# A change to a kernel

A Trainium2 kernel in raw Bass. Each change is traced through the code before it is run; then its result is given, and at the end why.

## The inputs

From the reference program:

~~~python
D_MODEL = 1024
BATCH = 1
SEQ = 512
DEPTH = 1
HEAD_DIM = 64
SB_WIDTH = D_MODEL // 2
N_HEADS_SB = SB_WIDTH // HEAD_DIM
DSA_WIDTH = D_MODEL // 2
N_HEADS_DSA = DSA_WIDTH // HEAD_DIM
KV_DIM = HEAD_DIM
IDX_HEADS = 8
IDX_DIM = 64
INDEX_TOPK_MAX = 256
BLOCK_Q = 128
REL_BUCKETS = 32
REL_MAX_DIST = 128
N_EXPERTS = 16
N_GROUPS = 4
EXPERTS_PER_GROUP = N_EXPERTS // N_GROUPS
TOP_K = 2
D_EXPERT = D_MODEL // 2
N_MOD = 6
EPS = 1e-6
IN_SIZES = [SB_WIDTH, SB_WIDTH, SB_WIDTH,
            DSA_WIDTH, KV_DIM, KV_DIM,
            IDX_HEADS * IDX_DIM, IDX_DIM, IDX_HEADS,
            D_MODEL, D_MODEL]
N_IN = int(sum(IN_SIZES))
IN_OFFSETS = [int(o) for o in np.cumsum(IN_SIZES)[:-1]]
kernel_name = "hybrid_stickbreak_dsa_grouped_moe_adaln"
_drawn_inputs = setup_inputs
def setup_inputs(seed: int = 0) -> dict:
    key = jax.random.key(seed)
    ks = jax.random.split(key, 20)
    f32 = jnp.float32
    nrm = lambda k, shape, s: jax.random.normal(k, shape, f32) * s
    return {
        "x": nrm(ks[0], (BATCH, SEQ, D_MODEL), 1.0),
        "c": nrm(ks[1], (BATCH, D_MODEL), 1.0),
        "w_ada": nrm(ks[2], (DEPTH, D_MODEL, N_MOD * D_MODEL), 0.5 * D_MODEL ** -0.5),
        "b_ada": nrm(ks[3], (DEPTH, N_MOD * D_MODEL), 0.02),
        "norm1_g": 1.0 + nrm(ks[4], (DEPTH, D_MODEL), 0.02),
        "w_in": nrm(ks[5], (DEPTH, D_MODEL, N_IN), D_MODEL ** -0.5),
        "q_norm_g": 1.0 + nrm(ks[6], (DEPTH, HEAD_DIM), 0.02),
        "k_norm_g": 1.0 + nrm(ks[7], (DEPTH, KV_DIM), 0.02),
        "rel_bias": nrm(ks[8], (REL_BUCKETS, N_HEADS_DSA), 0.5),
        "w_o_a": nrm(ks[9], (DEPTH, SB_WIDTH, D_MODEL), SB_WIDTH ** -0.5),
        "w_o_b": nrm(ks[10], (DEPTH, DSA_WIDTH, D_MODEL), DSA_WIDTH ** -0.5),
        "w_out": nrm(ks[11], (DEPTH, D_MODEL, D_MODEL), D_MODEL ** -0.5),
        "norm2_g": 1.0 + nrm(ks[12], (DEPTH, D_MODEL), 0.02),
        "router_w": nrm(ks[13], (D_MODEL, N_EXPERTS), D_MODEL ** -0.5),
        "router_b": nrm(ks[14], (N_EXPERTS,), 0.01),
        "w_gate": nrm(ks[15], (DEPTH, N_EXPERTS, D_MODEL, D_EXPERT), D_MODEL ** -0.5),
        "w_up": nrm(ks[16], (DEPTH, N_EXPERTS, D_MODEL, D_EXPERT), D_MODEL ** -0.5),
        "w_down": nrm(ks[17], (DEPTH, N_EXPERTS, D_EXPERT, D_MODEL), D_EXPERT ** -0.5),
    }
def setup_inputs(seed=0):
    import zlib
    import numpy as np
    out = dict(_drawn_inputs(seed))
    spreads = {}
    factors = {'norm1_g': 5.329,
     'q_norm_g': 8.0,
     'k_norm_g': 8.0,
     'rel_bias': 3.441,
     'norm2_g': 3.106,
     'router_b': 3.045}
    for name, (base, spread) in spreads.items():
        noise = np.random.default_rng([zlib.crc32(name.encode()), seed]).standard_normal(out[name].shape)
        drawn = base * np.exp(spread * noise) if base else spread * noise
        out[name] = __import__('jax').numpy.asarray(drawn.astype(out[name].dtype))
    for name, factor in factors.items():
        out[name] = (out[name] * factor).astype(out[name].dtype)
    return out
~~~

## The kernel

This version passes the check below. Parts that the changes do not touch are left out, as marked.

~~~python
from contextlib import ExitStack
import numpy as np
import concourse.bass as bass
from concourse import mybir
F32 = mybir.dt.float32
F32R = mybir.dt.float32r
BF16 = mybir.dt.bfloat16
I32 = mybir.dt.int32
ALU = mybir.AluOpType
ACT = mybir.ActivationFunctionType
AX = mybir.AxisListType
P = 128
D = 1024
S = 512
KD = D // P
NT = S // P
DH = 64
HEADS = 8
HW = HEADS * DH
# ... lines 20 to 24 left out
EPS = 1e-6
BUCKETS = 32
BUCKET_DIST = 128
BIAS_LEN = 640
# ... lines 29 to 34 left out
C_QA, C_KA, C_VA, C_QB = 0, HW, 2 * HW, 3 * HW
C_KVB = 4 * HW
C_QI = C_KVB + 2 * DH
C_KI = C_QI + HW
C_WI = C_KI + DH
C_GA = C_WI + HEADS
KVW = 2 * DH + HEADS
C_GB = C_GA + D
RAW = 4
SPL = 3
CH = 2048
EC = 6
E_RAW = 6
E_SPL = 4
# ... lines 49 to 56 left out
def hybrid_layer(nc, x, c, w_ada, b_ada, norm1_g, w_in, q_norm_g, k_norm_g, rel_bias, w_o_a, w_o_b,
                 w_out, norm2_g, router_w, router_b, w_gate, w_up, w_down, onehot, out):
    mod_d = nc.dram_tensor("mod_scratch", [2, 1, 2 * D], F32, kind="Internal").ap()
    bias_d = nc.dram_tensor("bias_scratch", [HEADS, BIAS_LEN], F32, kind="Internal").ap()
    BASE = 16640
# ... lines 62 to 68 stand in the diff
    act_lo = at("act_lo", [KD, S], F32R, 96)
    g_a = at("gate_a", [KD, S], F32, 16)
    g_b = at("gate_b", [KD, S], F32, 64)
    h2_hi = act_hi[:, :, :].rearrange("p k s -> p (k s)").rearrange("p (t d) -> p t d", t=NT)
    h2_lo = act_lo[:, :, :].rearrange("p k s -> p (k s)").rearrange("p (t d) -> p t d", t=NT)
    xres = at("xres", [NT, D], F32, 112)
# ... lines 75 to 84 left out
    va = at("va", [NT, HW], F32, 160)
    kiT = at("kiT", [S], F32, 168)
    kbT = at("kbT", [S], F32, 170)
    vb = at("vb", [NT, P], F32, 172)
    oh_sb = at("oh_sb", [BIAS_LEN], F32, 128)
# ... lines 90 to 100 stand in the diff
    ab = [at(f"ab{i}", [2, S - P * i], F32, 187 + (0, 4, 7, 9)[i]) for i in range(NT)]
    rel = at("relu_tmp", [2, S], F32, 197)
    lrow = [at(f"lrow{i}", [2, S], F32, 182 + 4 * i) for i in range(2)]
# ... lines 104 to 136 left out
    def tiny(name, shape, dt=F32):
        kb = small[0]
        n = int(np.prod(shape)) * (2 if dt == BF16 else 4)
        small[0] = kb + (n + 31) // 32 * 32 / 1024
        return at(name, shape, dt, kb)
    ident = tiny("ident", [P])
    ones = tiny("ones", [P])
    negones = tiny("negones", [P])
    negtri = tiny("negtri", [P])
    before = tiny("before", [P])
    identb = tiny("identb", [P], BF16)
    neg_ge = tiny("neg_ge", [P], BF16)
    neg_gt = tiny("neg_gt", [P], BF16)
# ... lines 150 to 155 stand in the diff
    epsc = tiny("epsc", [1])
    wi = tiny("wi", [NT, HEADS])
    st = tiny("st", [NT, 10])
# ... lines 159 to 167 left out
    with ExitStack() as ctx:
        psum = ctx.enter_context(nc.psum_tensor("ps", [P, 8, 512], F32))
        ps = [psum[:, i, :] for i in range(8)]
        zt = [psum[:, 0:2, :], psum[:, 2:4, :]]
        sd = psum[:, 5:7, :]
        def sem(name):
            return ctx.enter_context(nc.semaphore(name))
        wk = w_in[0].rearrange("(c k p) n -> c p k n", k=4, p=P)
        def cols(buf, n0, n1, nk=4):
            return buf[:, :].rearrange("p (k n) -> p k n", k=nk)[:, :, n0:n1]
        chunks = []
        def add_w(name, pieces, nk=4):
            chunks.append((name, nk, pieces))
        def add_in(name, col):
            for h in range(2):
# ... lines 183 to 203 stand in the diff
        wk8 = w_in[0].rearrange("(k p) n -> p k n", p=P)
        for g in range(8):
            add_w(f"g{g}", [(0, 256, wk8[:, :, C_GA + 256 * g:C_GA + 256 * g + 256])], 8)
# ... lines 207 to 215 left out
        N_RAW = len(chunks)
        first = {}
        for n, ch in enumerate(chunks):
# ... lines 219 to 244 stand in the diff
        pool_chain = sem("pool_chain")
        dve_chain = sem("dve_chain")
        act_chain = sem("act_chain")
        sc_ready = sem("sc_ready")
# ... lines 249 to 255 stand in the diff
        oa_ps, oa_hi, oa_sp = sem("oa_ps"), sem("oa_hi"), sem("oa_sp")
        side_ps, side_sb = sem("side_ps"), sem("side_sb")
        score_ok, score_cut = sem("score_ok"), sem("score_cut")
        mask_ready = sem("mask_ready")
        l_ps, l_sb, p_exp, p_norm, pT_ps, pT_sb = (
            sem(n) for n in ("l_ps", "l_sb", "p_exp", "p_norm", "pT_ps", "pT_sb"))
# ... lines 262 to 265 left out
        h2T_ps, h2T_sb, r_ps, r_exp, r_sel, pos_ps, route_ok = (
            sem(n) for n in ("h2T_ps", "h2T_sb", "router_ps", "router_exp", "route_sel", "pos_ps", "route_ok"))
        r_lg = sem("router_logits")
        sel_ready, hg_ps, hg_hi, hg_sp, g_ps, u_ps, silu_ok, hid_ok, hidT_ps, hidT_h, hidT_sp = (
            sem(n) for n in ("sel_ready", "hg_ps", "hg_hi", "hg_split", "gate_ps", "up_ps", "silu_ok", "hid_ok",
                             "hidT_ps", "hidT_hi", "hidT_split"))
        st_x1, idx_ok, y_sb, scat = sem("st_x1"), sem("slot_index"), sem("y_scaled"), sem("scattered")
# ... lines 273 to 279 stand in the diff
        SEGS += [("wo0", 0, False), ("wo1", 1, False)]
        seg_at = {name: n for n, (name, _, _) in enumerate(SEGS)}
        def seg_done(name, m):
            return 4 * seg_at[name] + m + 1
        def half_before(name):
            half = SEGS[seg_at[name]][1]
            return 4 * sum(1 for _, h, _ in SEGS[:seg_at[name]] if h == half)
        def bank(name, m):
            return ps[4 * SEGS[seg_at[name]][1] + m]
# ... lines 289 to 300 stand in the diff
        HP = HEADS // 2
        STEPS = [(hp, i) for hp in range(HP) for i in range(NT - 1, -1, -1)]
        def sp_tile(hp, i):
# ... lines 304 to 317 left out
        def _(sp):
            sp.dma_start(c_col[:, :], c[0].rearrange("(k p) -> p k", p=P),
                         allow_slow_non_contiguous=True).then_inc(ld_c, 16)
            def load(n):
                if raw_prev[n] is not None:
                    sp.wait_ge(chunk_split, raw_prev[n] + 1)
                name, nk, pieces = chunks[n]
# ... lines 325 to 335 stand in the diff
            dv = w_down[0].rearrange("e (c k p) d -> e c p k d", k=2, p=P)
            def load_e(z, r, src, nk, e, h):
                sp.dma_start(e_raw[r][:, :].rearrange("p (k n) -> p k n", k=nk),
                             src[bass.ds(e, 1), h].rearrange("a p k n -> (a p) k n")).then_inc(e_in[r], 16)
# ... lines 340 to 376 left out
        def _(pool):
            n_chain = [0]
            def link(ins):
                n_chain[0] += 1
                ins.then_inc(pool_chain, 1)
                pool.wait_ge(pool_chain, n_chain[0])
# ... lines 383 to 394 stand in the diff
            link(pool.memset(negones[:, :], -1.0))
            link(pool.memset(negtri[:, :], -1.0))
            tri(negtri, 0.0, ALU.is_ge, 0, 1, -1)
            link(pool.memset(before[:, :], 1.0))
            tri(before, 0.0, ALU.is_gt, 0, -1, 1)
            link(pool.memset(neg_ge[:, :], BIG_NEG))
# ... lines 401 to 407 stand in the diff
                      allow_small_or_imprecise_dtypes=True).then_inc(const_ready, 1)
            pool.dma_start(qkg[:, 0:DH], q_norm_g.partition_broadcast(P).rearrange("p a d -> p (a d)")).then_inc(ld_small, 16)
            pool.dma_start(qkg[:, DH:2 * DH], k_norm_g.partition_broadcast(P).rearrange("p a d -> p (a d)")).then_inc(ld_small, 16)
            pool.dma_start(rw[:, :, :], router_w.rearrange("(k p) e -> p k e", p=P)).then_inc(ld_small, 16)
            pool.dma_start(rb[:, :], router_b.partition_broadcast(P)).then_inc(ld_small, 16)
            pool.wait_ge(bias_sb, 1)
            pool.dma_start(bias_d, bv_sb[0:HEADS, :]).then_inc(st_bias, 16)
            def toep_load(half, signal):
# ... lines 416 to 424 stand in the diff
                    pool.wait_ge(evac[0], half_before("ada1") + 4)
                    pool.dma_start(mod_d[0], modrow[0:1, :]).then_inc(st_mod, 16)
            pool.wait_ge(evac[1], half_before("ada2") + 4)
            pool.dma_start(mod_d[1], modrow[0:1, :]).then_inc(st_mod, 16)
            for i in range(1, NT):
                pool.wait_ge(score_ok, HEADS * i)
                cut = score[(i - 1) % 2][:, P * i:P * i + P]
                pool.affine_select(out=cut, in_=cut, compare_op=ALU.is_ge, fill=FUTURE, base=0,
                                   pattern=[[-1, P]], channel_multiplier=1).then_inc(score_cut, 1)
# ... lines 434 to 470 left out
        def _(pe):
            def split_ready(n):
                pe.wait_ge(chunk_split, n + 1)
            def three(o, a, b, start, stop):
                pe.matmul(o, a[0], b[1], start=start, stop=False)
                pe.matmul(o, a[1], b[0], start=False, stop=False)
                return pe.matmul(o, a[0], b[0], start=False, stop=stop)
            def wpart(w, k, n0, n1):
                s_ = spl_slot[w]
                return (w_hi[s_][:, 512 * k + n0:512 * k + n1], w_lo[s_][:, 512 * k + n0:512 * k + n1])
            def seg(name, X, between=None):
                stationary = SEGS[seg_at[name]][2]
                if half_before(name):
                    pe.wait_ge(evac[SEGS[seg_at[name]][1]], half_before(name))
                raws = first[name]
                for ci, n in enumerate(raws):
                    split_ready(n)
                    if ci and between:
                        between()
                    for m in range(4):
                        for k in range(4):
                            kk = 4 * ci + k
                            go, end = ci == 0 and k == 0, ci == len(raws) - 1 and k == 3
                            xs = slice(0, S) if stationary else slice(P * m, P * m + P)
                            xx = tuple(part[:, kk, xs] for part in X)
                            if stationary:
                                last = three(bank(name, m)[:, :], wpart(w_of[n], k, P * m, P * m + P), xx, go, end)
                            else:
                                last = three(bank(name, m)[:, :], xx, wpart(w_of[n], k, 0, 512), go, end)
                        if ci == len(raws) - 1:
                            last.then_inc(seg_ready, 1)
                        elif m == 3:
                            last.then_inc(w_used, 1)
            def ada_seg(part):
                name = f"ada{part}"
                if half_before(name):
                    pe.wait_ge(evac[SEGS[seg_at[name]][1]], half_before(name))
                pe.wait_ge(chunk_split, first[name][-1] + 1)
# ... lines 509 to 552 stand in the diff
            seg("qi", H, lambda: ada_seg(2))
            def head(t, h, c0, c1):
                o = DH * (h % 2)
# ... lines 556 to 569 left out
            def suffix(m):
                hp, i = STEPS[m]
                pe.wait_ge(sp_ready, m + 1)
                for r in range(2):
# ... lines 574 to 577 left out
                    last = pe.matmul(zt[m % 2][:, r, 0:P], identb[:, :], neg_ge[:, :], start=False, stop=True,
                                     skip_group_check=True)
# ... lines 580 to 592 left out
            def side_task(kind, a, hp):
# ... lines 594 to 597 left out
                if kind == "idx":
                    for r in range(2):
                        last = pe.matmul(sd[:, r, 0:P * (a + 1)], head(qiT, 2 * hp + r, P * a, P * a + P),
                                         kiT[DH * r:DH * r + DH, 0:P * (a + 1)], start=True, stop=True,
                                         skip_group_check=True)
# ... lines 603 to 611 left out
            def gates_to(end):
                while n_fill[0] < min(end, 128):
                    t = n_fill[0]
                    n_fill[0] += 1
                    b, kk = t // 8, t % 8
                    n = first[f"g{b // 2}"][0]
                    s_ = spl_slot[w_of[n]]
# ... lines 619 to 775 left out
            def down(X, z0, z):
# ... lines 777 to 779 left out
                for h in range(2):
                    pe.wait_ge(e_split, z + h + 1)
                    s_ = (z0 + h) % E_SPL
# ... lines 783 to 838 left out
        def _(act):
            n_chain = [0]
            def link(ins):
                n_chain[0] += 1
                ins.then_inc(act_chain, 1)
                act.wait_ge(act_chain, n_chain[0])
            def high(n):
                w = w_of[n]
                act.wait_ge(raw_in[raw_slot[n]], fill[n])
                if spl_prev[w] is not None:
                    act.wait_ge(*used[spl_prev[w]])
                nk = chunks[n][1]
                top = max(b for _, b, _ in chunks[n][2])
                act.activation(cols(w_hi[spl_slot[w]], 0, top, nk), cols(raw[raw_slot[n]], 0, top, nk), ACT.Copy
# ... lines 853 to 881 stand in the diff
                for m in range(4):
                    act.wait_ge(seg_ready, seg_done(name, m))
# ... lines 884 to 892 stand in the diff
                    act.activation(modrow[0:1, 512 * m:512 * m + 512], bank(name, m)[0:1, :], ACT.Copy
                                   ).then_inc(evac[SEGS[seg_at[name]][1]], 1)
            act.wait_ge(seg_ready, seg_done("misc", 0))
            act.activation(kiT[:, :], bank("misc", 0)[:, :], ACT.Copy).then_inc(evac[1], 1)
            for r in range(2):
                act.wait_ge(seg_ready, seg_done("misc", 1 + r))
                kv = bank("misc", 1 + r)[:, 0:2 * KVW].rearrange("p (t n) -> p t n", t=2)
                rows = slice(2 * r, 2 * r + 2)
                for c_ in range(2):
# ... lines 902 to 919 stand in the diff
            high(next(todo))
            seg_copy("ka", kaT)
# ... lines 922 to 927 stand in the diff
            n_side = [0]
            def side_task(kind, a, hp):
                n = n_side[0]
# ... lines 931 to 988 left out
            def exps(p):
# ... lines 990 to 992 left out
                for r in range(2):
                    c_ = 2 * (p % 2) + r
                    act.activation(lrow[p % 2][:, r, 0:w], lrow[p % 2][:, r, 0:w], ACT.Exp, scale=-1.0,
                                   bias=nmax[:, c_:c_ + 1],
                                   accum_out=rsum[:, c_:c_ + 1]).then_inc(p_exp, 1)
# ... lines 998 to 1088 left out
            for tt in range(NT):
                act.wait_ge(r_lg, 1)
                act.activation(comb[:, tt, :], comb[:, tt, :], ACT.Exp, bias=nmax[:, tt:tt + 1],
                               accum_out=rsum[:, tt:tt + 1]).then_inc(r_exp, 1)
# ... lines 1093 to 1145 left out
        def _(dve):
            n_chain = [0]
            def link(ins):
                n_chain[0] += 1
                ins.then_inc(dve_chain, 1)
                dve.wait_ge(dve_chain, n_chain[0])
            def low(n):
# ... lines 1153 to 1155 left out
                s_ = spl_slot[w]
                hi, lo, r = (cols(t, 0, top, chunks[n][1]) for t in (w_hi[s_], w_lo[s_], raw[raw_slot[n]]))
                dve.tensor_tensor(lo, r, hi.bitcast(F32), ALU.subtract).then_inc(chunk_split, 1)
            def ada_step(n):
                part, k = int(chunks[n][0][3]), n_ada[0] % KD
                n_ada[0] += 1
                if k == 0:
                    dve.wait_ge(ld_bada[part], 16)
                dve.wait_ge(raw_in[raw_slot[n]], fill[n])
                a = acc[part % 2][:, :]
                dve.scalar_tensor_tensor(out=a, in0=raw[raw_slot[n]][:, :], scalar=sc_col[:, k:k + 1], in1=a,
# ... lines 1167 to 1213 stand in the diff
            dve.tensor_reduce(st[:, :, :], qk_sq[:, :, :, :], AX.X, ALU.add).then_inc(qk_var, 1)
            dve.wait_ge(qk_sd, 1)
            link(dve.reciprocal(st[:, :, :], st[:, :, :]))
            for tt in range(NT):
                link(dve.tensor_tensor(qkn[:, tt], qkn[:, tt], st[:, tt, :].unsqueeze(2).broadcast_to([P, 10, DH]), ALU.mult))
            dve.wait_ge(ld_small, 64)
            for tt in range(NT):
                dve.tensor_tensor(qkn[:, tt, 0:8], qkn[:, tt, 0:8],
                                  qkg[:, 0:DH].unsqueeze(1).broadcast_to([P, 8, DH]), ALU.mult)
# ... lines 1223 to 1229 stand in the diff
                dve.wait_ge(z_soft, m + 1)
                link(dve.scalar_tensor_tensor(out=t[:, :, :], in0=zt[m % 2][:, :, 0:S - P * i], scalar=0.0, in1=t[:, :, :],
                                              op0=ALU.max, op1=ALU.add))
# ... lines 1233 to 1293 left out
            def rows(p):
# ... lines 1295 to 1563 left out
~~~

## The check

Each version is built for the chip and then run in the instruction-level simulator with its race detector on. The run must end, and the outputs must be finite and agree with the reference within bounds. A version can fail by a data race, a semaphore race, a deadlock, NaN or inf, wrong values, a read of memory that it has not written, or a refusal by the build. The simulator fills memory that was never written with NaN and refuses most reads of bytes that still belong to an earlier tile.

## Change 1, to the kernel above

~~~diff
--- before.py
+++ after.py
@@ -62,7 +62,7 @@
     def at(name, shape, dt, kb):
         assert BASE + kb * 1024 + int(np.prod(shape[1:])) * (2 if dt == BF16 else 4) <= 229368
         return nc.alloc_sbuf_tensor_at(name, [P] + shape, dt, offset=BASE + int(kb * 1024))
-    raw = [at(f"raw{i}", [CH], F32, 8 * i) for i in range(RAW)]
+    raw = [at(f"raw{i}", [CH], F32, 8 * i) for i in range(RAW)] + [at(f"raw_early{i}", [CH], F32, 152 + 8 * i) for i in range(2)]
     w_hi = [at(f"w_hi{i}", [CH], F32R, 32 + 16 * i) for i in range(SPL)]
     w_lo = [at(f"w_lo{i}", [CH], F32R, 40 + 16 * i) for i in range(SPL)]
     act_hi = at("act_hi", [KD, S], F32R, 80)
@@ -90,11 +90,12 @@
     rel_sb = at("rel_sb", [HEADS], F32, 131)
     bv_sb = at("bv_sb", [BIAS_LEN], F32, 132)
     acc = [at(f"acc{i}", [2 * D], F32, 174 + 8 * i) for i in range(2)]
-    hn = [at(f"hn{i}", [D], F32, 182 + 4 * i) for i in range(2)]
+    xT = at("xT", [KD, S], F32, 136)
+    hfull = at("hfull", [4, S], F32, 190)
+    accm = [at(f"accm{i}", [S], F32, 198 + 2 * i) for i in range(2)]
+    junk1 = [at(f"junk1{i}", [D], F32, 144 + 4 * i) for i in range(2)]
+    bgrow = at("bgrow", [P], F32, 135)
     modrow = at("modrow", [2 * D], F32, 190)
-    shift1 = at("shift1", [D], F32, 190)
-    amp1 = at("amp1", [D], F32, 194)
-    g1row = at("g1row", [D], F32, 198)
     qk_sq = at("qk_sq", [NT, 10, DH], F32, 152)
     sp_late = [[at(f"sp{i}{b}", [2, S - P * i], F32, 174 + b * 3 + (i == 2)) for b in range(2)] for i in (2, 3)]
     sp_soon = [at(f"sp{i}", [2, S - P * i], F32, 180 + 4 * i) for i in range(2)]
@@ -150,6 +151,8 @@
     iota = tiny("iota", [P])
     c_col = tiny("c_col", [KD])
     sc_col = tiny("sc_col", [KD])
+    bg = tiny("bg", [3, KD])
+    mod1 = tiny("mod1", [2, KD])
     qkg = tiny("qkg", [2 * DH])
     rw = tiny("rw", [KD, N_EXP])
     rb = tiny("rb", [N_EXP])
@@ -183,21 +186,40 @@
                 add_w(name, [(0, 512, wk[h][:, :, col:col + 512])])
         ada = w_ada[0].rearrange("(k p) n -> k p n", p=P)
         ada_list = [(f"ada{part}", 1, [(0, 2 * D, ada[k][:, part * 2 * D:(part + 1) * 2 * D].unsqueeze(1))])
-                    for part in range(3) for k in range(KD)]
-        chunks += ada_list[:KD]
-        for h in range(2):
-            add_w("misc", [(0, 2 * DH, wk[h][:, :, C_KVB:C_KVB + 2 * DH]),
-                           (2 * DH, 2 * DH + HEADS, wk[h][:, :, C_WI:C_WI + HEADS]),
-                           (KVW, KVW + DH, wk[h][:, :, C_KI:C_KI + DH]),
-                           (KVW + DH, KVW + 2 * DH, wk[h][:, :, C_KI:C_KI + DH])])
-        add_in("qb", C_QB)
+                    for part in (1, 2) for k in range(KD)]
+        PARTS = [(0,), (1,), (2, 3), (4, 5), (6, 7)]
+        MQW = KVW + 2 * DH + HW
+        def mod1_at(u, n0, n1):
+            return ps[3 if u == 1 else 7][:, 8 * u + n0:8 * u + n1]
+        def add_mq(ks):
+            nk = len(ks)
+            rows = w_in[0][P * ks[0]:P * ks[0] + P * nk].rearrange("(k p) n -> p k n", p=P)
+            add_w("mq", [(0, 2 * DH, rows[:, :, C_KVB:C_KVB + 2 * DH]),
+                         (2 * DH, KVW, rows[:, :, C_WI:C_WI + HEADS]),
+                         (KVW, KVW + DH, rows[:, :, C_KI:C_KI + DH]),
+                         (KVW + DH, KVW + 2 * DH, rows[:, :, C_KI:C_KI + DH]),
+                         (KVW + 2 * DH, MQW, rows[:, :, C_QB:C_QB + HW])], nk)
+        def add_mod(ks):
+            n, a = P * len(ks), P * ks[0]
+            step = KD // len(ks)
+            for c0 in range(0, KD, step):
+                rows = w_ada[0][P * c0:P * c0 + P * step].rearrange("(k p) n -> p k n", p=P)
+                add_w("ad0", [(0, n, rows[:, :, D + a:D + a + n]), (n, 2 * n, rows[:, :, a:a + n])], step)
+        add_mq(PARTS[0])
+        add_mod(PARTS[0])
+        add_mod(PARTS[1])
+        add_mq(PARTS[1])
+        for ks in PARTS[2:]:
+            add_mod(ks)
+            add_mq(ks)
+        N_EARLY = len(chunks)
         add_in("qa", C_QA)
         add_in("ka", C_KA)
         add_in("qi", C_QI)
         add_in("va", C_VA)
-        mixed, rest = chunks[:KD], ada_list[KD:]
-        for ch, n in zip(chunks[KD:], (1, 2, 2, 2, 2, 2, 2, 2, 1, 0, 0, 0)):
-            mixed += [ch] + rest[:n]
+        mixed, rest = chunks[:N_EARLY], ada_list
+        for ch, n in zip(chunks[N_EARLY:], (0, 0, 4, 4, 3, 5, 0, 0)):
+            mixed += rest[:n] + [ch]
             rest = rest[n:]
         chunks = mixed
         N_PROJ = len(chunks)
@@ -219,26 +241,28 @@
             first.setdefault(ch[0], []).append(n)
         w_of = {}
         for n, ch in enumerate(chunks):
-            if not ch[0].startswith("ada"):
+            if not ch[0].startswith("ad"):
                 w_of[n] = len(w_of)
         N_W = len(w_of)
         W_PROJ = w_of[N_PROJ]
-        raw_slot = [n % RAW if n < N_PROJ else (n - N_PROJ) % 2 for n in range(N_RAW)]
+        raw_slot = [n % (RAW + 2) if n < N_EARLY else (n - N_EARLY) % RAW if n < N_PROJ else (n - N_PROJ) % 2
+                    for n in range(N_RAW)]
         spl_slot = [w % SPL if w < W_PROJ else (w - W_PROJ) % 2 for w in range(N_W)]
         raw_prev = [max([m for m in range(n) if raw_slot[m] == raw_slot[n]], default=None) for n in range(N_RAW)]
         spl_prev = [max([v for v in range(w) if spl_slot[v] == spl_slot[w]], default=None) for w in range(N_W)]
-        slot_count, fill = [0] * RAW, []
+        slot_count, fill = [0] * (RAW + 2), []
         for n, ch in enumerate(chunks):
             slot_count[raw_slot[n]] += 16 * len(ch[2])
             fill.append(slot_count[raw_slot[n]])
-        raw_in = [sem(f"raw_in{i}") for i in range(RAW)]
+        raw_in = [sem(f"raw_in{i}") for i in range(RAW + 2)]
         chunk_split = sem("chunk_split")
         hi_ready = sem("hi_ready")
         w_used = sem("w_used")
-        ld_x, ld_c, ld_rows, ld_small, ld_rel = (sem(n) for n in ("ld_x", "ld_c", "ld_rows", "ld_small", "ld_rel"))
+        ld_x = [sem(f"ld_x_tile{i}") for i in range(NT)]
+        ld_c, ld_bg, ld_small, ld_rel = (sem(n) for n in ("ld_c", "ld_bias_gain", "ld_small", "ld_rel"))
         ld_toepA, ld_toepB, ld_x2, ld_g1, ld_r2, ld_g2 = (
             sem(n) for n in ("ld_toepA", "ld_toepB", "ld_x2", "ld_gate1", "ld_rows2", "ld_gate2"))
-        ld_bada = [sem(f"ld_bada{i}") for i in range(3)]
+        ld_bada = {part: sem(f"ld_bada{part}") for part in (1, 2)}
         gate_ps, gate_sb, gate_sig = sem("gates_ps"), sem("gates_sb"), sem("gates_sig")
         st_bias, st_mod, st_out = sem("st_bias"), sem("st_mod"), sem("st_out")
         const_ready = sem("const_ready")
@@ -249,7 +273,10 @@
         bias_ps, bias_sb = sem("bias_ps"), sem("bias_sb")
         seg_ready = sem("seg_ready")
         evac = [sem("evac_low"), sem("evac_high")]
-        h_ss, h_rs, h_rows, hT_ps, hT_hi, hT_sp = (sem(n) for n in ("h_ss", "h_rs", "h_rows", "hT_ps", "hT_hi", "hT_sp"))
+        ident_ok, eps_ok, bg_sb = sem("ident_ok"), sem("eps_ok"), sem("bias_gain_sb")
+        h_ss, h_sd, h_rows, xT_ps, xT_dve, xT_act, hT_hi, hT_sp = (
+            sem(n) for n in ("h_ss", "h_sd", "h_rows", "xT_ps", "xT_by_dve", "xT_by_act", "hT_hi", "hT_sp"))
+        mod1_ps, mod1_sb, h_dve, h_act = (sem(n) for n in ("mod1_ps", "mod1_sb", "h_by_dve", "h_by_act"))
         qk_var, qk_sd, qk_norm = sem("qk_var"), sem("qk_sd"), sem("qk_norm")
         z_ps, z_soft, sp_ready, s_ps, a_ready = (
             sem(n) for n in ("z_ps", "z_soft", "sp_ready", "s_ps", "a_ready"))
@@ -273,7 +300,7 @@
         tab_ok, ws_ps, posm_ok = sem("slot_table"), sem("slot_ps"), sem("posm_ok")
         e_in = [sem(f"expert_in{i}") for i in range(E_RAW)]
         e_top, e_split, e_used = sem("expert_hi"), sem("expert_split"), sem("expert_used")
-        SEGS = [("ada0", 0, None), ("misc", 1, None), ("qb", 0, False), ("qa", 1, True), ("ada1", 0, None),
+        SEGS = [("misc", 1, None), ("qb", 0, False), ("qa", 1, True), ("ada1", 0, None),
                 ("ka", 1, True), ("ada2", 1, None), ("qi", 0, True), ("va", 1, False)]
         for half in range(2):
             SEGS += [(f"oa{half}", 0, True), (f"ob{half}", 1, True)]
@@ -289,12 +316,12 @@
         used, n_used = [], 0
         for n, ch in enumerate(chunks):
             name = ch[0]
-            if name[:3] == "ada":
+            if name[:2] == "ad":
                 continue
             if name[0] == "g":
                 used.append((gate_ps, 2 * int(name[1]) + 2))
-            elif n == first[name][-1] or name == "misc":
-                used.append((seg_ready, seg_done(name, 3)))
+            elif n == first[name][-1]:
+                used.append((seg_ready, seg_done("qb" if name == "mq" else name, 3)))
             else:
                 n_used += 1
                 used.append((w_used, n_used))
@@ -325,11 +352,10 @@
                 r = raw_slot[n]
                 for a, b, src in pieces:
                     sp.dma_start(cols(raw[r], a, b, nk), src).then_inc(raw_in[r], 16)
-            for n in range(3):
-                load(n)
-            sp.dma_start(xres[:, :, :], x[0].rearrange("(t p) d -> p t d", p=P)).then_inc(ld_x, 16)
-            sp.dma_start(g1row[:, :], norm1_g.partition_broadcast(P).rearrange("p a d -> p (a d)")).then_inc(ld_rows, 16)
-            for n in range(3, N_RAW):
+            xv = x[0].rearrange("(t p) d -> p t d", p=P)
+            for tt in range(NT):
+                sp.dma_start(xres[:, tt], xv[:, tt]).then_inc(ld_x[tt], 16)
+            for n in range(N_RAW):
                 load(n)
             gv = w_gate[0].rearrange("e (c k p) f -> e c p k f", k=4, p=P)
             uv = w_up[0].rearrange("e (c k p) f -> e c p k f", k=4, p=P)
@@ -383,12 +409,14 @@
             def tri(t, fill, op, base, cm, step):
                 link(pool.affine_select(out=t[:, :], in_=t[:, :], compare_op=op, fill=fill, base=base,
                                         pattern=[[step, P]], channel_multiplier=cm))
-            link(pool.memset(acc[0][:, :], 0.0))
-            pool.dma_start(acc[0][0:1, :], b_ada[:, 0:2 * D]).then_inc(ld_bada[0], 16)
             pool.dma_start(oh_sb[0:BUCKETS, :], onehot).then_inc(ld_rel, 16)
             pool.dma_start(rel_sb[0:BUCKETS, :], rel_bias).then_inc(ld_rel, 16)
+            pool.dma_start(bgrow[0:2 * KD, :], b_ada[0, 0:2 * D].rearrange("(r p) -> r p", p=P)).then_inc(ld_bg, 16)
+            pool.dma_start(bgrow[2 * KD:3 * KD, :], norm1_g[0].rearrange("(r p) -> r p", p=P)).then_inc(ld_bg, 16)
             link(pool.memset(ident[:, :], 0.0))
-            tri(ident, 1.0, ALU.not_equal, 0, 1, -1)
+            pool.affine_select(out=ident[:, :], in_=ident[:, :], compare_op=ALU.not_equal, fill=1.0, base=0,
+                               pattern=[[-1, P]], channel_multiplier=1).then_inc(ident_ok, 1)
+            pool.memset(epsc[:, :], EPS).then_inc(eps_ok, 1)
             link(pool.memset(identb[:, :], 0.0))
             tri(identb, 1.0, ALU.not_equal, 0, 1, -1)
             link(pool.memset(ones[:, :], 1.0))
@@ -401,7 +429,6 @@
             tri(neg_ge, 0.0, ALU.is_ge, 0, 1, -1)
             link(pool.memset(neg_gt[:, :], BIG_NEG))
             tri(neg_gt, 0.0, ALU.is_gt, 0, -1, 1)
-            link(pool.memset(epsc[:, :], EPS))
             pool.iota(iota[:, :], pattern=[[1, P]], base=0, channel_multiplier=0,
                       allow_small_or_imprecise_dtypes=True).then_inc(const_ready, 1)
             pool.iota(tid[:, :], pattern=[[P, NT]], base=0, channel_multiplier=1,
@@ -416,9 +443,6 @@
                 pool.dma_start(toep[half][:, :, :], bass.AP(tensor=bias_d.tensor, offset=1 + 4 * half * BIAS_LEN,
                                                             ap=[[1, P], [BIAS_LEN, 4], [1, S]])).then_inc(signal, 16)
             for part in (1, 2):
-                if part == 1:
-                    pool.wait_ge(hT_ps, 2 * NT)
-                pool.wait_ge(seg_ready, seg_done("ada0", 3))
                 link(pool.memset(acc[part % 2][:, :], 0.0))
                 pool.dma_start(acc[part % 2][0:1, :], b_ada[:, part * 2 * D:(part + 1) * 2 * D]).then_inc(ld_bada[part], 16)
                 if part == 2:
@@ -509,44 +533,93 @@
                 for m in range(4):
                     pe.matmul(bank(name, m)[:, :], ones[:, :], acc[part % 2][:, 512 * m:512 * m + 512],
                               start=True, stop=True).then_inc(seg_ready, 1)
-            pe.wait_ge(const_ready, 1)
             pe.wait_ge(ld_rel, 32)
             pe.matmul(ps[6][0:HEADS, 0:512], rel_sb[0:BUCKETS, :], oh_sb[0:BUCKETS, 0:512], start=True, stop=True)
             pe.matmul(ps[7][0:HEADS, 0:BIAS_LEN - 512], rel_sb[0:BUCKETS, :], oh_sb[0:BUCKETS, 512:BIAS_LEN],
                       start=True, stop=True).then_inc(bias_ps, 1)
-            ada_seg(0)
+            pe.wait_ge(ident_ok, 1)
+            pe.wait_ge(ld_bg, 32)
+            pe.matmul(ps[7][:, 256:256 + 3 * KD], bgrow[0:3 * KD, :], ident[0:3 * KD, 0:3 * KD], start=True, stop=True
+                      ).then_inc(bias_ps, 1)
+            def x_turned(tt, k, dst):
+                return pe.transpose(ps[dst][:, P * tt:P * tt + P], xres[:, tt, P * k:P * k + P], ident[:, :])
             for tt in range(NT):
                 pe.wait_ge(h_rows, tt + 1)
-                for g in range(2):
-                    n = 2 * tt + g
-                    if n == 0:
-                        pe.wait_ge(bias_sb, 1)
-                    if n >= 4:
-                        pe.wait_ge(hT_sp, n - 3)
-                    for k in range(4):
-                        last = pe.transpose(ps[4 + n % 4][:, P * k:P * k + P],
-                                            hn[tt % 2][:, 512 * g + P * k:512 * g + P * k + P], ident[:, :])
-                    last.then_inc(hT_ps, 1)
-            pe.wait_ge(hT_sp, 2 * NT)
+                if tt == 0:
+                    pe.wait_ge(bias_sb, 1)
+                for k in range(KD - 1):
+                    last = x_turned(tt, k, k)
+            last.then_inc(xT_ps, 1)
+            def mod1_direct(u):
+                n = first["ad0"][u]
+                pe.wait_ge(raw_in[raw_slot[n]], fill[n])
+                for j in range(2):
+                    for k in range(KD):
+                        a = 2 * P * k + P * j
+                        last = pe.matmul(mod1_at(u, j, j + 1), raw[raw_slot[n]][:, a:a + P], sc_col[:, k:k + 1],
+                                         start=(k == 0), stop=(k == KD - 1))
+                last.then_inc(mod1_ps, 1)
+            def mod1_sums(u):
+                split_ready(first["ad0"][2 * u - 1])
+                for j in range(4):
+                    last = pe.matmul(mod1_at(u, j, j + 1), accm[u % 2][:, P * j:P * j + P], ones[:, 0:1],
+                                     start=True, stop=True)
+                last.then_inc(mod1_ps, 1)
             H = (act_hi, act_lo)
-            pe.wait_ge(evac[1], half_before("misc"))
-            ma, mb = first["misc"]
-            split_ready(mb)
-            def misc_group(o, n0, n1, tt):
-                for kk in range(KD):
-                    w = w_of[(ma, mb)[kk // 4]]
-                    if tt is None:
-                        last = three(o, wpart(w, kk % 4, n0, n1), tuple(x_[:, kk, :] for x_ in H), kk == 0, kk == KD - 1)
-                    else:
-                        last = three(o, tuple(x_[:, kk, P * tt:P * tt + P] for x_ in H), wpart(w, kk % 4, n0, n1),
-                                     kk == 0, kk == KD - 1)
-                return last
-            misc_group(bank("misc", 0)[:, :], KVW, KVW + 2 * DH, None).then_inc(seg_ready, 1)
+            def mq_part(u):
+                ks = PARTS[u]
+                n = first["mq"][u]
+                w = w_of[n]
+                s_ = spl_slot[w]
+                wide = CH // len(ks)
+                split_ready(n)
+                final = u == len(PARTS) - 1
+                def wp(i, n0, n1):
+                    return w_hi[s_][:, wide * i + n0:wide * i + n1], w_lo[s_][:, wide * i + n0:wide * i + n1]
+                b0 = bank("misc", 0)
+                for i, kk in enumerate(ks):
+                    pe.wait_ge(hT_sp, kk + 1)
+                    if kk == 0:
+                        pe.wait_ge(xT_dve, 3)
+                    last = three(b0[:, :], wp(i, KVW, KVW + 2 * DH), tuple(x_[:, kk, :] for x_ in H), kk == 0, kk == KD - 1)
+                if final:
+                    last.then_inc(seg_ready, 1)
+                for tt in range(NT):
+                    if u == 0 and tt == 2:
+                        pe.wait_ge(xT_act, 4)
+                    o = bank("misc", 1 + tt // 2)[:, KVW * (tt % 2):KVW * (tt % 2) + KVW]
+                    for i, kk in enumerate(ks):
+                        xh, xl = (x_[:, kk, P * tt:P * tt + P] for x_ in H)
+                        wh, wl = wp(i, 0, KVW)
+                        pe.matmul(o, xh, wl, start=(kk == 0 and tt % 2 == 0), stop=False, skip_group_check=True)
+                        pe.matmul(o, xl, wh, start=False, stop=False, skip_group_check=True)
+                        last = pe.matmul(o, xh, wh, start=False, stop=(kk == KD - 1), skip_group_check=True)
+                    if final and tt % 2:
+                        last.then_inc(seg_ready, 1 + tt // 2)
+                for m in range(4):
+                    if m == 3 and u == 0:
+                        pe.wait_ge(mod1_sb, 2)
+                    if m == 2 and 2 <= u + 1 < len(PARTS):
+                        mod1_sums(u + 1)
+                    for i, kk in enumerate(ks):
+                        last = three(bank("qb", m)[:, :], tuple(x_[:, kk, P * m:P * m + P] for x_ in H),
+                                     wp(i, KVW + 2 * DH, MQW), kk == 0, kk == KD - 1)
+                    if final:
+                        last.then_inc(seg_ready, 1)
+                if not final:
+                    last.then_inc(w_used, 1)
+            pe.wait_ge(sc_ready, 1)
+            mod1_direct(0)
+            pe.wait_ge(xT_dve, 1)
             for tt in range(NT):
-                last = misc_group(bank("misc", 1 + tt // 2)[:, KVW * (tt % 2):KVW * (tt % 2) + KVW], 0, KVW, tt)
-                if tt % 2:
-                    last.then_inc(seg_ready, 1 + tt // 2)
-            seg("qb", H)
+                last = x_turned(tt, KD - 1, KD - 2)
+            last.then_inc(xT_ps, 1)
+            pe.wait_ge(xT_act, 3)
+            mod1_direct(1)
+            pe.wait_ge(const_ready, 1)
+            for u in range(len(PARTS)):
+                mq_part(u)
+            pe.wait_ge(mod1_sb, len(PARTS))
             seg("qa", H)
             ada_seg(1)
             seg("ka", H)
@@ -853,29 +926,43 @@
                                ).then_inc(hi_ready, 1)
             act.wait_ge(ld_c, 16)
             act.activation(sc_col[:, :], c_col[:, :], ACT.Silu).then_inc(sc_ready, 1)
-            act.wait_ge(bias_ps, 1)
-            act.activation(bv_sb[0:HEADS, 0:512], ps[6][0:HEADS, 0:512], ACT.Copy)
-            act.activation(bv_sb[0:HEADS, 512:BIAS_LEN], ps[7][0:HEADS, 0:BIAS_LEN - 512], ACT.Copy).then_inc(bias_sb, 1)
-            act.wait_ge(ld_x, 16)
+            act.preload_act_table_set("sqrt_and_others")
+            act.wait_ge(eps_ok, 1)
             for tt in range(NT):
-                act.activation(hn[tt % 2][:, :], xres[:, tt, :], ACT.Square, accum_out=st[:, tt, 0:1]).then_inc(h_ss, 1)
-                if tt < NT - 1:
-                    act.wait_ge(h_ss, tt + 1)
-            act.wait_ge(h_ss, NT)
-            act.wait_ge(const_ready, 1)
-            act.activation(st[:, :, 1:2], st[:, :, 0:1], ACT.Sqrt, bias=epsc[:, 0:1], scale=1.0 / D).then_inc(h_rs, 1)
+                act.wait_ge(ld_x[tt], 16)
+                act.activation(junk1[tt % 2][:, :], xres[:, tt, :], ACT.Square, accum_out=st[:, tt, 0:1]).then_inc(h_ss, 1)
+                act.wait_ge(h_ss, tt + 1)
+                act.activation(st[:, tt, 1:2], st[:, tt, 0:1], ACT.Sqrt, bias=epsc[:, 0:1], scale=1.0 / D).then_inc(h_sd, 1)
             raws = [n for n in range(N_RAW) if n in w_of]
             todo = iter(raws)
-            for _ in range(2):
+            def x_copy(k, src, n):
+                act.wait_ge(xT_ps, n)
+                act.activation(xT[:, k, :], ps[src][:, :], ACT.Copy).then_inc(xT_act, 1)
+            def h_high(u):
+                ks = PARTS[u]
+                act.wait_ge(mod1_sb, u + 1)
+                if len(ks) == 2:
+                    k = ks[1]
+                    act.wait_ge(xT_dve, 3)
+                    act.wait_ge(xT_act, 4)
+                    act.activation(hfull[:, k % 4, :], xT[:, k, :], ACT.Identity, bias=mod1[:, 0, k:k + 1],
+                                   scale=mod1[:, 1, k:k + 1]).then_inc(h_act, 1)
+                act.wait_ge(h_dve, u + 1)
+                act.activation(act_hi[:, ks[0], :], hfull[:, ks[0] % 4, :], ACT.Copy).then_inc(hT_hi, 1)
+                if len(ks) == 2:
+                    act.wait_ge(h_act, u - 1)
+                    act.activation(act_hi[:, ks[1], :], hfull[:, ks[1] % 4, :], ACT.Copy).then_inc(hT_hi, 1)
+            high(next(todo))
+            for k in (1, 2, 3):
+                x_copy(k, k, 1)
+            h_high(0)
+            x_copy(KD - 1, KD - 2, 2)
+            high(next(todo))
+            h_high(1)
+            for u in range(2, len(PARTS)):
                 high(next(todo))
-            for m in range(2):
-                act.wait_ge(seg_ready, seg_done("ada0", m))
-                act.activation(shift1[:, 512 * m:512 * m + 512], bank("ada0", m)[:, :], ACT.Copy).then_inc(evac[0], 1)
-            for n in range(2 * NT):
-                act.wait_ge(hT_ps, n + 1)
-                tt, g = n // 2, n % 2
-                act.activation(act_hi[:, 4 * g:4 * g + 4, P * tt:P * tt + P],
-                               ps[4 + n % 4][:, :].rearrange("p (k s) -> p k s", k=4), ACT.Copy).then_inc(hT_hi, 1)
+                h_high(u)
+            high(next(todo))
             high(next(todo))
             def seg_copy(name, dst, scale=1.0):
                 half = SEGS[seg_at[name]][1]
@@ -884,9 +971,7 @@
                     act.activation(dst[:, m, :], bank(name, m)[:, :], ACT.Copy, scale=scale).then_inc(evac[half], 1)
             def mod_rows(part):
                 name = f"ada{part}"
-                if part == 1:
-                    act.wait_ge(h_rows, NT)
-                else:
+                if part == 2:
                     act.wait_ge(st_mod, 16)
                 for m in range(4):
                     act.wait_ge(seg_ready, seg_done(name, m))
@@ -902,18 +987,13 @@
                     act.activation(vb[:, rows, DH * c_:DH * c_ + DH], kv[:, :, DH:2 * DH], ACT.Copy)
                     act.activation(qkn[:, rows, 8 + c_, :], kv[:, :, 0:DH], ACT.Copy)
                 act.activation(wi[:, rows, :], kv[:, :, 2 * DH:KVW], ACT.Copy).then_inc(evac[1], 1 + r)
-            high(next(todo))
-            high(next(todo))
-            high(next(todo))
             for m in range(4):
                 act.wait_ge(seg_ready, seg_done("qb", m))
                 act.activation(qkn[:, m, 0:8, :].rearrange("p h d -> p (h d)"), bank("qb", m)[:, :], ACT.Copy
                                ).then_inc(evac[0], 1)
             high(next(todo))
-            act.wait_ge(qk_var, 1)
-            act.activation(st[:, :, :], st[:, :, :], ACT.Sqrt, bias=epsc[:, 0:1], scale=1.0 / DH).then_inc(qk_sd, 1)
+            act.wait_ge(st_bias, 16)
             high(next(todo))
-            act.wait_ge(st_bias, 16)
             seg_copy("qa", qaT, SCALE)
             high(next(todo))
             mod_rows(1)
@@ -922,6 +1002,8 @@
             high(next(todo))
             mod_rows(2)
             high(next(todo))
+            act.wait_ge(qk_var, 1)
+            act.activation(st[:, :, :], st[:, :, :], ACT.Sqrt, bias=epsc[:, 0:1], scale=1.0 / DH).then_inc(qk_sd, 1)
             seg_copy("qi", qiT)
             high(next(todo))
             act.preload_act_table_set("natural_log_exp_and_others")
@@ -1167,47 +1249,85 @@
                                          op0=ALU.mult, op1=ALU.add).then_inc(chunk_split, 1)
                 dve.wait_ge(chunk_split, n + 1)
             n_ada = [0]
-            dve.wait_ge(sc_ready, 1)
             todo = iter(range(N_RAW))
             def raw_chunks(count):
                 for _ in range(count):
                     n = next(todo, None)
                     if n is not None:
                         low(n) if n in w_of else ada_step(n)
-            raw_chunks(KD)
-            dve.wait_ge(h_rs, 1)
-            link(dve.reciprocal(st[:, :, 1:2], st[:, :, 1:2]))
-            dve.wait_ge(ld_rows, 16)
-            for m in range(2, 4):
-                dve.wait_ge(seg_ready, seg_done("ada0", m))
-                a = 512 * (m - 2)
-                dve.scalar_tensor_tensor(out=amp1[:, a:a + 512], in0=bank("ada0", m)[:, :], scalar=1.0,
-                                         in1=g1row[:, a:a + 512], op0=ALU.add, op1=ALU.mult).then_inc(evac[0], 1)
-            dve.wait_ge(evac[0], 4)
+            dve.wait_ge(bias_ps, 2)
+            dve.tensor_copy(bv_sb[0:HEADS, 0:512], ps[6][0:HEADS, 0:512])
+            dve.tensor_copy(bv_sb[0:HEADS, 512:BIAS_LEN], ps[7][0:HEADS, 0:BIAS_LEN - 512])
+            dve.tensor_copy(bg[:, :, :].rearrange("p a k -> p (a k)"), ps[7][:, 256:256 + 3 * KD]).then_inc(bias_sb, 1)
+            dve.wait_ge(bias_sb, 1)
+            link(dve.tensor_scalar(bg[:, 1, :], bg[:, 1, :], 1.0, None, ALU.add))
             for tt in range(NT):
-                if tt >= 2:
-                    dve.wait_ge(hT_ps, 2 * (tt - 1))
-                link(dve.scalar_tensor_tensor(out=hn[tt % 2][:, :], in0=xres[:, tt, :], scalar=st[:, tt, 1:2],
-                                              in1=amp1[:, :], op0=ALU.mult, op1=ALU.mult))
-                dve.tensor_tensor(hn[tt % 2][:, :], hn[tt % 2][:, :], shift1[:, :], ALU.add).then_inc(h_rows, 1)
-                if tt >= 1:
-                    for g in range(2):
-                        n = 2 * (tt - 1) + g
-                        dve.wait_ge(hT_hi, n + 1)
-                        dst = act_lo[:, 4 * g:4 * g + 4, P * (tt - 1):P * tt]
-                        dve.tensor_tensor(dst, ps[4 + n % 4][:, :].rearrange("p (k s) -> p k s", k=4),
-                                          act_hi[:, 4 * g:4 * g + 4, P * (tt - 1):P * tt].bitcast(F32), ALU.subtract
-                                          ).then_inc(hT_sp, 1)
-                if tt == 1:
-                    raw_chunks(1)
-            for g in range(2):
-                n = 2 * (NT - 1) + g
-                dve.wait_ge(hT_hi, n + 1)
-                dve.tensor_tensor(act_lo[:, 4 * g:4 * g + 4, P * (NT - 1):S],
-                                  ps[4 + n % 4][:, :].rearrange("p (k s) -> p k s", k=4),
-                                  act_hi[:, 4 * g:4 * g + 4, P * (NT - 1):S].bitcast(F32), ALU.subtract
+                dve.wait_ge(h_sd, tt + 1)
+                link(dve.reciprocal(st[:, tt, 1:2], st[:, tt, 1:2]))
+                dve.tensor_scalar(xres[:, tt, :], xres[:, tt, :], st[:, tt, 1:2], None, ALU.mult).then_inc(h_rows, 1)
+            raw_chunks(1)
+            dve.wait_ge(xT_ps, 1)
+            for k in (6, 4, 5):
+                dve.tensor_copy(xT[:, k, :], ps[k][:, :]).then_inc(xT_dve, 1)
+            def mod1_cols(u):
+                ks = PARTS[u]
+                dve.wait_ge(mod1_ps, u + 1)
+                for i, k in enumerate(ks):
+                    last = dve.scalar_tensor_tensor(out=mod1[:, 1, k:k + 1], in0=mod1_at(u, i, i + 1),
+                                                    scalar=bg[:, 1, k:k + 1], in1=bg[:, 2, k:k + 1], op0=ALU.add,
+                                                    op1=ALU.mult)
+                if u < 2:
+                    next(todo)
+                    last.then_inc(chunk_split, 1)
+                a, b = ks[0], ks[-1] + 1
+                dve.tensor_tensor(mod1[:, 0, a:b], mod1_at(u, len(ks), 2 * len(ks)), bg[:, 0, a:b], ALU.add
+                                  ).then_inc(mod1_sb, 1)
+            def h_full(u):
+                k = PARTS[u][0]
+                dve.wait_ge(mod1_sb, u + 1)
+                if k == 1:
+                    dve.wait_ge(xT_act, 1)
+                if k == 2:
+                    dve.wait_ge(xT_act, 2)
+                if k >= 4:
+                    dve.wait_ge(xT_dve, 3)
+                src = xT[:, k, :] if k else ps[0][:, :]
+                dve.tensor_scalar(hfull[:, k % 4, :], src, mod1[:, 1, k:k + 1], mod1[:, 0, k:k + 1], ALU.mult, ALU.add
+                                  ).then_inc(h_dve, 1)
+            def h_low(k):
+                dve.wait_ge(hT_hi, k + 1)
+                dve.tensor_tensor(act_lo[:, k, :], hfull[:, k % 4, :], act_hi[:, k, :].bitcast(F32), ALU.subtract
                                   ).then_inc(hT_sp, 1)
-            raw_chunks(first["ka"][0] + 1 - KD - 1)
+            def mod1_step(u):
+                for c_ in range(2):
+                    n = next(todo)
+                    dve.wait_ge(raw_in[raw_slot[n]], fill[n])
+                    for q in range(4):
+                        w_ = raw[raw_slot[n]][:, 512 * q:512 * q + 512]
+                        k = 4 * c_ + q
+                        if k == 0:
+                            link(dve.tensor_scalar(accm[u % 2][:, :], w_, sc_col[:, 0:1], None, ALU.mult))
+                        else:
+                            last = dve.scalar_tensor_tensor(out=accm[u % 2][:, :], in0=w_, scalar=sc_col[:, k:k + 1],
+                                                            in1=accm[u % 2][:, :], op0=ALU.mult, op1=ALU.add)
+                            if q < 3:
+                                link(last)
+                    last.then_inc(chunk_split, 1)
+                    dve.wait_ge(chunk_split, n + 1)
+            for u in range(2):
+                mod1_cols(u)
+                h_full(u)
+                h_low(u)
+            raw_chunks(1)
+            dve.wait_ge(sc_ready, 1)
+            for u in range(2, len(PARTS)):
+                mod1_step(u)
+                raw_chunks(1)
+                mod1_cols(u)
+                h_full(u)
+                for k in PARTS[u]:
+                    h_low(k)
+            raw_chunks(first["va"][0] - N_EARLY)
             dve.wait_ge(evac[0], half_before("ada1"))
             qv = qkn[:, :, :, :].rearrange("p t h d -> p (t h d)")
             link(dve.tensor_tensor(qk_sq[:, :, :, :].rearrange("p t h d -> p (t h d)"), qv, qv, ALU.mult))
@@ -1223,7 +1343,7 @@
                 last = dve.tensor_tensor(qkn[:, tt, 8:10], qkn[:, tt, 8:10],
                                          qkg[:, DH:2 * DH].unsqueeze(1).broadcast_to([P, 2, DH]), ALU.mult)
             last.then_inc(qk_norm, 1)
-            raw_chunks(first["g0"][0] - first["ka"][0])
+            raw_chunks(2)
             def softplus(m):
                 hp, i = STEPS[m]
                 t = sp_tile(hp, i)
~~~

### Trace

1. Hunks in order.
 - `raw` gains two buffers at 152–168 KiB. `hn`, `shift1`, `amp1`, `g1row` go; `xT` (136–152), `hfull` (190–198), `accm` (198–202), `junk1` (144–152) and `bgrow` (135) come. Tiny `bg`, `mod1` are added.
 - Chunks: `mq` and `ad0` parts replace `misc`, `qb`, `ada0`; ada parts 1 and 2 are redistributed. `raw_slot`, `fill`, `w_of`, `used` and SEGS follow.
 - Semaphores: `ld_x` becomes a list; `ident_ok`, `eps_ok`, `bias_ps`/`bias_sb`, `xT_*`, `mod1_*`, `h_dve`/`h_act` are new or reused.
 - SP load order; Pool setup without the `ada0` waits; PE transposes, `mod1_direct`, `mod1_sums`, `mq_part`; ACT norm, `h_high`, moved `high` calls and q/k Sqrt; DVE scaling, `mod1_cols`, `h_full`, `h_low`, `mod1_step`.

2. Chunk numbers. mq0=0, ad0=1, ad0=2, mq1=3, ad0=4,5, mq2=6, ad0=7,8, mq3=9, ad0=10,11, mq4=12, so `N_EARLY`=13. Then qa 13,14; ada1 15–18; ka0 19; ada1 20–23; ka1 24; ada2 25–27; qi0 28; ada2 29–33; qi1 34; va 35,36; g0 37. `mod1_direct(u)` takes ad0 entries 1,2. `mod1_sums(u)` takes index 2u-1, giving 5, 8, 11. DVE consumes 0, 1, 2, 3, then (4,5,6), (7,8,9), (10,11,12), so `chunk_split` counts in chunk order.

3. Raw reuse. Chunk 7 (slot 1) waits `chunk_split` 2, whose increment in `mod1_cols(0)` follows `mod1_ps` 1, so PE has read chunk 1. Chunk 10 (slot 4) waits 5, chunk 12 waits 7, chunk 13 (slot 0) waits 13. Each wait on `fill[n]` equals all DMAs issued on that slot, since the next load is gated. No partial count can satisfy it.

4. Widths. MQW = 136+128+512 = 776, inside 2048 for one k and 1024 for two. `wide` matches `cols`. ad0 has 8×256 or 4×512 elements, exactly CH. In `mod1_direct`, j=0 is scale and j=1 shift; in `mod1_sums`, columns 0,1 scale and 2,3 shift. `mod1_at(u, len(ks), ...)` picks shift. `bg` rows are shift, scale, gain, and 1 is added to scale. The formula (ada+b+1)*g and the old halves agree.

5. Do the biases and early banks collide? PE writes ps6 and ps7 and DVE copies them after `bias_ps` 2. PE transposes only after `bias_sb` 1. Banks 0–6 are filled before `xT_ps` 1. Then DVE reads 6,4,5, ACT reads 1,2,3, and PE writes only 7, then bank 6 after `xT_dve` 1, then bank 3 after `xT_act` 3. These waits keep every bank single-user.

6. `mq_part(0)`. Bank 4 waits `hT_sp` 1 and `xT_dve` 3; that also covers bank 5. Bank 6 waits `xT_act` 4. Bank 0 was read by `h_full(0)`, which `hT_sp` 1 follows. Bank 3 waits `mod1_sb` 2. The scale read has no `mod1_sb` increment, but the following shift instruction is on VectorE, whose queue the Trainium skill's PSUM page calls strict FIFO; the same instruction's effects reach ACT through `mod1_sb`.

7. Could `start` in bank 5 lose a partial sum? tt=0, kk=0 starts and clears the whole bank's bits; tt=1 begins without start in columns 136–271 and overwrites; later parts all accumulate. The PSUM page's rule for two groups in a bank (first_mm only on the first) is met. ps7 groups of `mod1_sums` are each finished before the next start, and clearing leaves data.

8. SBUF aliases. `junk1` over `xT` k=4–7: `xT_ps` follows all `h_rows`, which follow all Squares. `hfull` k%4: k=4 is written after `h_low(0)`; ACT writes k=5 after `mod1_sb` 4, behind `h_low(1)` on DVE; k=7 likewise after `h_low(3)`. `modrow` over `hfull` follows ada1 on PE, after `hT_sp` 8. `accm[0]` at u=4 is rewritten after `mod1_ps` 3. `acc[1]` at 182–190 has no new early user, so the removed Pool waits leave no hazard there. `qk_sq` 152–162 over `raw_early`: last users 10,11 are long split.

9. `accm` chain: each step links, and q=3 uses `chunk_split` plus its wait. `st` columns: Square is awaited via `h_ss`, Sqrt via `h_sd`, and the reciprocal is linked. `epsc` is awaited by `eps_ok`, `ident` by `ident_ok`, and `ones` by `const_ready` before any sum. `sc_col` is awaited by both PE and DVE.

10. Deadlock among early parts? `mq_part(1)` at m=2 needs `chunk_split` 6; DVE reaches it without PE's help beyond `mod1_ps` 2. DVE then does low(6), needing ACT's third `high` (split slot 2, free). `mod1_cols(2)` gets `mod1_ps` 3. ACT `high(9)` needs `w_used` 1, `high(12)` needs 2, the two qa ones 3 and 4; mq parts 0–3 give one each. The circle never closes.

11. Segment counts. misc gives 1+1+2, qb 4, totals 8. `evac[1]` reaches 4 before qa; PE also waits `mod1_sb` 5 for ps7. ACT highs: ka0, ka1 (needs qa0 used), qi0 (qa done), qi1 (ka0 used), va0 (ka done), va1 (qi0 used). Each needed PE work precedes on evacuations ACT has already issued: qa copy, `mod_rows(1)`, ka copy.

12. Moved q/k Sqrt. DVE takes 22 chunks (13–34), then squares and raises `qk_var`. ACT has passed high(qi1) before, so low(34) is fed. After `qk_sd`, DVE does 35,36. g0 is w=13, slot 0, whose previous owner is w=12, va1. ACT's `high` of g0 therefore waits for va's end, seg 32. That needs `evac[1]` 16 (`mod_rows(2)`, earlier on ACT) and low(36), also fed. PE's call of `seg("va", H)` is in left-out lines; nothing printed places ACT work after g0 ahead of it.

13. Left out: addresses of `qaT`, `kaT`, `qkn`, the start of `small`, and the reload of `xres`, which is now scaled in place. `ld_x2` exists among the semaphores, but its load is not printed. `xT` and `raw_early` die before any post-projection write, so projection tiles there cause no conflict. New tiny growth is 160 bytes; its total cannot be formed.

14. Legality. Pool touches only SBUF; DVE ops have one PSUM input each; ACT Identity takes [P,1] scale and bias.

15. Forecast: no fault follows from the printed lines. The riskiest access is the first mq matmuls over the transposed-x and `mod1` banks, closed by `pe.wait_ge(xT_dve, 3)`, `pe.wait_ge(xT_act, 4)` and `pe.wait_ge(mod1_sb, 2)`. Remaining doubt is va1 before g0 and the unseen layout. A pass is expected.

Verdict before the run: it passes the check (chance of passing: 82 in 100).

### Result

The version deadlocked.

~~~text
DeadlockException: Deadlock detected!
simulate(): machine quiescent with 56 timeline(s) still parked — deadlock:
  core 0 I-3080: parked on SemWait { wait: SyncWait { sync_type: semaphore, id: 106, ant_name: Some("chunk_split"), wait_mode: sem_ge_imm, wait_value: Some(53), wait_reg: None }, receive_overhead_ns: 29 }
  core 0 I-3097: parked on Dev
~~~

## Trying a fix

The message shows an instruction parked on `chunk_split` for 53; the rest is cut. `g0` is chunk 37, `g0` to `g7` end at 44, and likely eight output-projection chunks (lines left out) end at 52, so 53 needs every chunk. Before `softplus` the old VectorE code consumed 8 + 1 + (ka - 8) + (g0 - ka) = g0 + 1 chunks, `g0` included. The new code consumes 13, then 35 - 13 = 22, then 2: 37, leaving chunk 37 out. Later unprinted calls likely kept their counts, so each runs one chunk behind and chunk 52 is never split. `raw_chunks(2)` set this off. The repair can restore the count g0 + 1 there, after `qk_norm`, because ScalarE already raises `g0`'s high part in its printed fourteenth `high`.

~~~diff
--- before.py
+++ after.py
@@ -1344,5 +1344,5 @@
                                          qkg[:, DH:2 * DH].unsqueeze(1).broadcast_to([P, 2, DH]), ALU.mult)
             last.then_inc(qk_norm, 1)
-            raw_chunks(2)
+            raw_chunks(first["g0"][0] + 1 - first["va"][0])
             def softplus(m):
                 hp, i = STEPS[m]
~~~

The call now takes 3 chunks, 35 to 37, so the later calls start at chunk 38 and the last one should reach `chunk_split` 53. The new wait is for `g0`'s high part, which needs the end of `va`; both `va` splits come first on VectorE, so no circle follows from printed lines. Doubt remains over where `seg("va", H)` stands and over late faults such as the reload of `xres`. A pass is likelier than not. Chance of passing: 85 in 100.

The patched version passed the check.

The run confirms that taking `g0` before `softplus` cures the fault; it was not run on a chip. The message itself shows that `chunk_split` never reached 53. The order and the counts of the left-out calls and the eight output-projection chunks stay guesses from left-out lines. The patch weakens no wait and takes back no part of the change. The split of `g0` now waits for the end of `va`, through ScalarE's `high`, before `softplus` starts.

## Why change 1 failed

The deciding rule comes from the code: a wait for n + 1 on `chunk_split` passes only after VectorE has processed n + 1 chunks. Before the change, the printed calls consumed `g0` ahead of `softplus`, which kept every later call at its arranged place. A chip would be harmed too: the Trainium skill's page on debugging hangs lists unsatisfiable semaphore waits as a cause of hangs.

The trace in hindsight. Step 12 passed over the fault: "After `qk_sd`, DVE does 35,36." It counted the new schedule correctly but never compared it with the removed calls. The last hunk replaces `raw_chunks(first["g0"][0] - first["ka"][0])` with `raw_chunks(2)`, and that discrepancy could be found without a left-out line, though the exact later wait could not.

Step 12 also followed ACT's `high` for `g0` but never asked when DVE would perform `low(37)`.

Step 6 rests the scale instruction's completion on VectorE's strict FIFO and the later `mod1_sb` increment. The patched version keeps those lines and passed with the race detector on, so the run gives no reason to call that step false. Step 15's claim that no fault follows from the printed lines is false: the missing chunk can be counted from them.

To carry over. When a change rewrites the calls that advance a shared chunk iterator, sum the chunks taken up to each unchanged stage before and after, relative to a named chunk such as `g0`. A difference of one shifts every later split even if the early stages balance.
